# A change to a kernel

A Trainium2 kernel in raw Bass. Each change is traced through the code before it is run; then its result is given, and at the end why.

## The inputs

From the reference program:

~~~python
D_MODEL = 1024
BATCH = 1
SEQ = 256
DEPTH = 2
CHUNK = 64
HEAD_DIM = 64
N_SELF_HEADS = 12
N_DIFF_HEADS = 6
N_MEM_HEADS = 4
N_MEM = 256
SELF_WIDTH = N_SELF_HEADS * HEAD_DIM
MEM_WIDTH = N_MEM_HEADS * HEAD_DIM
IN_WIDTH = 3 * SELF_WIDTH + MEM_WIDTH
LEFT_CHUNKS = 8
BAND = (LEFT_CHUNKS + 1) * CHUNK
REL_CLIP = 128
N_REL = 2 * REL_CLIP + 1
Q_BLOCK = 128
D_FF = 2816
ROPE_THETA = 10000.0
EPS = 1e-6
NEG_INF = -1e30
N_MIXERS = 2
N_A_LAYERS = (DEPTH + 1) // 2
N_B_LAYERS = DEPTH // 2
DEPTH_2 = 1
N_MIXERS_2 = 3
N_LAYERS_A = len(range(0, DEPTH_2, N_MIXERS_2))
N_LAYERS_B = len(range(1, DEPTH_2, N_MIXERS_2))
N_LAYERS_C = len(range(2, DEPTH_2, N_MIXERS_2))
DEEPNORM_ALPHA = (2.0 * DEPTH_2) ** 0.25
DEEPNORM_BETA = (8.0 * DEPTH_2) ** -0.25
LN_EPS = 1e-5
A_HEADS = 8
A_HEAD_DIM = D_MODEL // A_HEADS
MOBA_BLOCK = 256
MOBA_TOPK = 3
MOBA_Q_CHUNK = 16
REL_BUCKETS = 32
REL_MAX_DIST = 128
B_GROUPS = 8
B_WIDTH = 2 * D_MODEL
B_CHUNK = 128
C_HEADS = 4
C_CHUNK = 64
def setup_inputs(seed=0):
    out = dict(first_inputs(seed))
    for name, value in second_inputs(seed + 1).items():
        if name != "x":
            out[name + "_2"] = value
    return out
def setup_inputs(seed=0):
    import zlib
    import numpy as np
    out = dict(_drawn_inputs(seed))
    spreads = {}
    factors = {'mem_norm': 6.696,
     'mem_q_norm': 8.0,
     'mem_k_norm': 8.0,
     'a_q_norm': 4.641,
     'a_k_norm': 6.18,
     'b_q_norm': 2.953,
     'b_k_norm': 2.827,
     'b_lambda_k1': 2.8,
     'b_lambda_k2': 2.752,
     'b_subln': 3.146,
     'moe_b_router_2': 2.833,
     'moe_b_gate_up_2': 8.0,
     'moe_b_down_2': 8.0}
    for name, (base, spread) in spreads.items():
        noise = np.random.default_rng([zlib.crc32(name.encode()), seed]).standard_normal(out[name].shape)
        drawn = base * np.exp(spread * noise) if base else spread * noise
        out[name] = __import__('jax').numpy.asarray(drawn.astype(out[name].dtype))
    for name, factor in factors.items():
        out[name] = (out[name] * factor).astype(out[name].dtype)
    return out
~~~

## The kernel

This version passes the check below. Parts that the changes do not touch are left out, as marked.

~~~python
from contextlib import ExitStack
import math
import numpy as np
import concourse.bass as bass
from concourse import mybir
F32 = mybir.dt.float32
F32R = mybir.dt.float32r
BF16 = mybir.dt.bfloat16
I32 = mybir.dt.int32
ALU = mybir.AluOpType
ACT = mybir.ActivationFunctionType
AX = mybir.AxisListType
P = 128
D = 1024
KT = D // P
# ... lines 16 to 22 left out
N_E = 32
# ... lines 24 to 38 left out
CH = 2048
RAW = 6
CUT = 3
# ... lines 42 to 50 left out
EXPERT_C = 6
SLOTS = 64
ROUNDS = S // SLOTS
EV = ROUNDS * N_E
QUADS = N_E // 4
ROUND_C = N_E * EXPERT_C
RING = 8
PAIRS = N_E // 2
PIECES = N_E - 3
GATHERS = N_E + 2
BIAS_STEP = 3
# ... lines 62 to 68 stand in the diff
def n_diff(groups, n):
    return sum(g["diff"] for g in groups[:n + 1])
def build(nc, a, out):
    with ExitStack() as ctx:
# ... lines 73 to 78 stand in the diff
        w_lo = sb("w_lo", [P, CUT, CH], F32R, cuts)
        cuts.close()
        w_free = sb("w_free", [P, 2 * CUT, CH])
        x = sb("x", [P, TB, D])
        nat_more = sb("nat_more", [P, 2, CH])
        nat, more_raw = nat_more[:, 0, :].rearrange("p (b d) -> p b d", b=TB), nat_more[:, 1, :]
        ident = sb("ident", [P, P])
        gcol = sb("gcol", [P, 80])
        grow = sb("grow", [P, P])
        qscale = sb("qscale", [P, 4])
        stat = sb("stat", [P, 16])
        bias_parts = sb("bias_parts", [96, 2 * D], BF16)
        tables = ExitStack()
        bt = sb("bt", [P, 1024], stack=tables)
        bc = bt[:, 0:512]
        tables.close()
        router_rows = ExitStack()
        wr = sb("wr", [P, KT, N_E], stack=router_rows)
        lg_row = sb("lg_row", [P, N_E], stack=router_rows)
        router_rows.close()
        h_rows = sb("h_rows", [P, 2, 512])
        before_experts = ExitStack()
# ... lines 101 to 111 left out
        before_experts.close()
# ... lines 113 to 122 left out
        late = ExitStack()
        down_bias = sb("down_bias", [N_E, D], stack=late)
        y_part = ExitStack()
        y_hi = sb("y_hi", [P, 512], F32R, y_part)
        y_part.close()
# ... lines 128 to 142 left out
        late.close()
        router_turned = ExitStack()
        centred_T = sb("centred_T", [P, TB, KT, P], stack=router_turned)
        router_turned.close()
        turned_rows = ExitStack()
        xT_hi = sb("xT_hi", [P, KT, S], F32R, turned_rows)
        xT_lo = sb("xT_lo", [P, KT, S], F32R, turned_rows)
        ffn = ExitStack()
# ... lines 151 to 156 left out
        ffn.close()
        att = ExitStack()
# ... lines 159 to 165 left out
        att.close()
        moe, first_gain, first_bias = ExitStack(), ExitStack(), ExitStack()
        kept_0 = sb("kept_0", [P, CH], stack=moe)
        ln0_gain = sb("ln0_gain", [P, D], stack=first_gain)
        first_gain.close()
        xs_even = sb("xs_even", [P, KT, 2, SLOTS], stack=moe)
        kept_1 = sb("kept_1", [P, CH], stack=moe)
        ln0_bias = sb("ln0_bias", [P, D], stack=first_bias)
        first_bias.close()
        xs_odd = sb("xs_odd", [P, KT, 2, SLOTS], stack=moe)
        late_raw = sb("late_raw", [P, 2, CH], stack=moe)
        kept_more = sb("kept_more", [P, 2, CH], stack=moe)
# ... lines 178 to 182 left out
        up_last = xs_odd[:].rearrange("p k e s -> p (k e s)")[:, 0:512]
        m_sig, m_u, m_u_last = gate_part, up_part, up_last
        ln1_gain, ln1_bias = kept_more[:, 0, 0:D], kept_more[:, 0, D:2 * D]
        halves_of = lambda t: t.rearrange("p (k n) -> p k n", k=2)
        kept = ([halves_of(kept_0[:])[:, 0], halves_of(kept_0[:])[:, 1], halves_of(kept_1[:])[:, 0], halves_of(kept_1[:])[:, 1]],
                [kept_more[:, k // 2, (k % 2) * D:(k % 2 + 1) * D] for k in range(4)])
# ... lines 189 to 194 stand in the diff
        ps = ctx.enter_context(nc.psum_tensor("ps", [P, 8, 512], F32))
        qk_flat = qkT[:].rearrange("p a b -> p (a b)")
        rel_rows = probT[:].rearrange("p a b c -> p (a b c)")
        strip = more_raw.rearrange("p (h w) -> p h w", h=8)
        strip_b = nat[:, 0, :].rearrange("p (h w) -> p h w", h=4)
        mem = prob[:].rearrange("p a b c -> p (a b c)").rearrange("p (b d) -> p b d", b=TB)
        ext = nc.dram_tensor("ext", (3, 12, 512), F32)
        raw_loaded = [sem(f"raw_loaded{i}") for i in range(RAW)]
        hi_made, lo_made, chunk_used = sem("hi_made"), sem("lo_made"), sem("chunk_used")
# ... lines 204 to 259 left out
        slot_loaded = [sem(f"slot_loaded{k}") for k in range(RING)]
        block = ctx.enter_context(nc.Block())
        c_ffn1 = lambda i: i * LAYER_C
        c_kv = lambda i: i * LAYER_C + FFN_C
        c_in = lambda i: c_kv(i) + KV_C
        c_out = lambda i: c_in(i) + IN_C
        c_ffn2 = lambda i: c_out(i) + OUT_C
        c_moba = 2 * LAYER_C
        c_moba_out = c_moba + MOBA_IN_C
# ... lines 269 to 278 stand in the diff
        strip_parts = [w[:, (c_out(0) + 2) % CUT, :].rearrange("p (h w) -> p h w", h=8) for w in (w_hi, w_lo)]
        T_FFN1, T_MEM, T_MIX, T_O, T_FFN2 = range(5)
        t_of = lambda i, which: 4 * i + which - (i == 0 and which == T_FFN2)
        t_moba, t_moe = 9, 10
        n_of = lambda i, which: 4 * i + (which if which < 3 else 3)
        normed_of = lambda i, which: 2 * i + which - T_MEM
# ... lines 285 to 323 left out
        def _(sp):
            def load_chunk(c, src, laps=0, shape=None):
                if not isinstance(laps, int) or c + LAP * laps >= RAW:
                    sp.wait_ge(lo_made, LAP * laps + (c - RAW + 1))
                dst = raw[:, c % RAW, :].rearrange("p (a n) -> p a n", a=shape)
                sp.dma_start(dst, src).then_inc(raw_loaded[c % RAW], 16)
            def ffn_chunks(c0, wg, wu, wd):
                gsrc = lambda w, j: w.rearrange("(k p) f -> p k f", p=P)[:, :, bass.ds(j * 256, 256)]
                dsrc = lambda j: wd.rearrange("(j k p) n -> j p k n", p=P, k=2)[j]
                dsl = lambda j: wd[bass.ds(j * 256, 256), :].rearrange("(k p) n -> p k n", p=P)
                if c0 == 0:
                    first = raw[:, 0, :].rearrange("p (a n) -> p a n", a=KT)
                    sp.dma_start(first[:, 0:4, :], gsrc(wg, 0)[:, 0:4, :]).then_inc(first_loaded, 16)
                    sp.dma_start(first[:, 4:8, :], gsrc(wg, 0)[:, 4:8, :]).then_inc(raw_loaded[0], 16)
# ... lines 338 to 363 left out
            def load_strips(n, dst, h0, heads):
                for h in range(heads):
                    src = bass.AP(ext, (n * 12 + h0 + h) * 512, [[1, P], [1, REL_W]])
                    sp.dma_start(dst[:, h, :], src).then_inc(strip_loaded, 16)
            tok = lambda t: t.rearrange("(b p) d -> p b d", p=P)
            rows = lambda v, n: bass.AP(v.tensor, v.offset, [[0, P], [1, n]])
# ... lines 370 to 406 left out
            product_chunks(c_moba, a["a_w_in_2"][0], range(2))
            store_rows(1, 8)
            load_strips(1, strip, 0, 8)
            product_chunks(c_moba + 4, a["a_w_in_2"][0], range(2, 6))
            product_chunks(c_moba_out, a["a_w_out_2"][0], range(2))
            def expert_chunk(part, e, j, t, laps=0):
# ... lines 413 to 424 stand in the diff
                    expert_chunk("gate_up", N_E - 1, j, t + j, laps)
                for j in range(2):
                    expert_chunk("down", N_E - 2, j, t + 4 + j, laps)
                own_rows = lambda j: a["moe_w_down_2"][0][N_E - 1, 512 * j:512 * (j + 1), :].rearrange("(p k) n -> p k n", k=4)
                sp.wait_ge(chunk_used, used_no(t + 6, laps) - RING)
                src, dst = own_rows(0), slots[(t + 6) % RING].rearrange("p (a n) -> p a n", a=4)
                sp.dma_start(dst[:, 0:2, :], src[:, 0:2, :]).then_inc(ahead_rows, 16)
                sp.dma_start(dst[:, 2:4, :], src[:, 2:4, :]).then_inc(slot_loaded[(t + 6) % RING], 16)
                sp.wait_ge(chunk_used, used_no(t + 7, laps) - RING)
                src, dst = own_rows(1), slots[(t + 7) % RING].rearrange("p (a n) -> p a n", a=4)
                sp.dma_start(dst[:, 0:2, :], src[:, 0:2, :]).then_inc(first_rows, 16)
# ... lines 436 to 448 stand in the diff
                sp.dma_start(halves_of(t[:]), whole_rows(0)[:, 2 * h:2 * h + 2, :]).then_inc(kept_loaded[0], 16)
            sp.wait_ge(lo_made, MOE_C0 - RAW + 2)
            expert_chunk("gate_up", 0, 0, 0)
            sp.wait_ge(scored, u_moba + 4)
            expert_chunk("gate_up", 0, 2, 2)
            expert_chunk("gate_up", 0, 3, 3)
            sp.wait_ge(lo_made, MOE_C0 - RAW + 4)
            expert_chunk("gate_up", 0, 1, 1)
            sp.wait_ge(o_made, u_moba + 4)
            sp.dma_start(ln0_gain[:], rows(a["ln_g_2"][0, 0], D)).then_inc(moe_loaded, 16)
            sp.dma_start(ln0_bias[:], rows(a["ln_b_2"][0, 0], D)).then_inc(moe_loaded, 16)
            sp.dma_start(masks[:], a["c_masks"]).then_inc(moe_loaded, 16)
            sp.dma_start(wr[:], a["moe_w_router_2"][0].rearrange("(k p) e -> p k e", p=P)).then_inc(moe_loaded, 16)
            sp.dma_start(lg_row[:], rows(a["moe_b_router_2"][0], N_E)).then_inc(moe_loaded, 16)
            sp.dma_start(kept_more[:].rearrange("p a (k n) -> p (a k) n", k=2), whole_rows(1)).then_inc(kept_loaded[1], 16)
# ... lines 464 to 473 stand in the diff
            sp.wait_ge(crowd_made, 1)
            more = sp.value_load(crowd_i[0:1, 0:1], min_val=0, max_val=ROUNDS - 1)
            for e in range(1, LOOP_S[0]):
                step_loads(e, e)
            with sp.Fori(0, LOOPS) as it:
                for s in LOOP_S:
# ... lines 480 to 482 left out
            def more_loads(r):
                laps = round_laps(r)
                for j in range(4):
                    expert_chunk("gate_up", 0, j, j, laps)
# ... lines 487 to 495 left out
            sp.wait_ge(chunk_used, ROUND_C * more + (MOE_C0 + KEPT_T[1] + 1))
# ... lines 497 to 547 left out
        def _(sc):
            def cut(c, laps=0):
                sc.wait_ge(raw_loaded[c % RAW], 16 * (c // RAW + 1) + 16 * laps)
                if c >= CUT:
                    sc.wait_ge(chunk_used, c + 1 + LAP * laps - CUT)
                sc.activation(w_hi[:, c % CUT, :], raw[:, c % RAW, :], ACT.Copy).then_inc(hi_made, 1)
# ... lines 554 to 616 left out
            def project(g0, c0, order, dst, heads_of=None, before_read=None, turned=()):
                for n, col in enumerate(order):
# ... lines 619 to 633 left out
                    sc.wait_ge(chunk_used, c + 2)
# ... lines 635 to 662 left out
            def attend(u0, groups, later_tiles=None, ending=None):
# ... lines 664 to 692 left out
                def remainder():
                    sc.wait_ge(ext_stored, 16)
                    if u0 == 0:
                        sc.wait_ge(heads_ready, 4)
                        sc.wait_ge(chunk_used, c_out(0))
# ... lines 698 to 795 left out
            for r, name, n in ((64, "mem_q_norm", 2), (66, "mem_k_norm", 2), (68, "a_q_norm", 1), (69, "a_k_norm", 1)):
                sc.dma_start(grow[r:r + n, :].rearrange("i (h d) -> i h d", h=2),
                             bass.AP(a[name].tensor, a[name].offset, [[HD, n], [0, 2], [1, HD]])).then_inc(rows_loaded, 16)
            sc.dma_start(grow[70:78, :], a["ln_b_2"][0, 0].rearrange("(k p) -> k p", p=P)).then_inc(rows_loaded, 16)
            sc.wait_ge(eps_made, 2)
            for i in range(2):
# ... lines 802 to 804 left out
                if i == 0:
# ... lines 806 to 808 left out
                    sc.activation(w_hi[:, 0, 0:CH // 2], raw[:, 0, 0:CH // 2], ACT.Copy).then_inc(first_hi, 1)
                    turn(0, gain0[T_FFN1], 0, range(1, 2))
                    sc.wait_ge(raw_loaded[0], 16)
                    sc.activation(w_hi[:, 0, CH // 2:CH], raw[:, 0, CH // 2:CH], ACT.Copy).then_inc(hi_made, 1)
# ... lines 813 to 821 left out
                sc.wait_ge(chunk_used, c_kv(i) + 2)
# ... lines 823 to 853 left out
            def read_gate(t, laps):
                sc.wait_ge(chunk_used, used_no(t, laps))
# ... lines 856 to 864 left out
            def outputs(e, par, t, laps, bank=2):
                sc.wait_ge(pickT_made, e + 1)
                sc.wait_ge(chunk_used, used_no(t, laps))
                sc.activation(y_hi[:], ps[:, bank, :], ACT.Identity, scale=slot_gate[:, par:par + 1]).then_inc(y_hi_made, 1)
            def step(base, s, laps):
                e, t = base + s, step_t(s)
# ... lines 871 to 877 stand in the diff
                gate_rows(e)
                turned_picks(e, 0)
                sc.wait_ge(m_act_made, e + 1)
                read_gate(t + 3, laps)
                gate_rows(e + 1, 0)
                sc.wait_ge(m_gu_made, e + 2)
                outputs(e, 0, t + 5, laps)
                sc.wait_ge(scattered, r + 1)
                turned_picks(e + 1, 1)
            def last_outputs(r):
                outputs(N_E * r + N_E - 1, 1, step_t(N_E - 2) + 7, round_laps(r), 0)
# ... lines 889 to 919 left out
        def _(ve):
            def cut(c, laps=0):
                ve.wait_ge(hi_made, c + 1 + LAP * laps)
                ve.tensor_tensor(w_lo[:, c % CUT, :], raw[:, c % RAW, :], w_hi[:, c % CUT, :].bitcast(F32),
                                 ALU.subtract).then_inc(lo_made, 1)
            def cut_half(c, h):
                cols = slice(h * CH // 2, (h + 1) * CH // 2)
                ve.wait_ge(hi_made, c + 1)
                ins = ve.tensor_tensor(w_lo[:, c % CUT, cols], raw[:, c % RAW, cols], w_hi[:, c % CUT, cols].bitcast(F32),
# ... lines 929 to 955 left out
            def ffn_step(g, c, slot, laps=0):
                by_block = lambda t: t.rearrange("p (f s) -> p f s", f=2)
                over = row_scale[:].unsqueeze(1).to_broadcast([P, 2, S])
                own = gated[:, slot, :]
                ve.wait_ge(chunk_used, c + 1 + LAP * laps)
                ve.tensor_tensor(by_block(own), by_block(ps[:, 2 * slot, :]), over, ALU.mult).then_inc(gate_scaled, 1)
                ve.wait_ge(sig_made, g + 1)
                ve.tensor_tensor(own, own, sig[:, slot, :], ALU.mult).then_inc(gated_made, 1)
                ve.wait_ge(gated_made, 2 * g + 1)
                ve.tensor_tensor(by_block(own), by_block(own), over, ALU.mult).then_inc(gated_made, 1)
                ve.wait_ge(gated_made, 2 * g + 2)
                ve.wait_ge(chunk_used, c + 2 + LAP * laps)
# ... lines 968 to 971 left out
            def ffn_phase(f, c0, others=(), last=None, first_tile=None):
# ... lines 973 to 997 left out
                for h in range(2):
                    if h and first_tile:
                        first_tile()
                    ve.wait_ge(*((down_half, 2 * f + 2), (chunk_used, c0 + FFN_C))[h])
# ... lines 1002 to 1004 left out
            def project(g0, c0, n_groups, add=None, heads_of=None, stats=None, before_heads=None, before_second=None,
                        after_cuts=None, outs_before=0, bank0=4, first_tile=None):
                for n in range(n_groups):
# ... lines 1008 to 1029 left out
                    if n == n_groups - 1:
                        for b in range(TB):
                            if b and first_tile:
                                first_tile()
                            ve.wait_ge(*((out_half, outs_before + 1), (chunk_used, c + 2))[b])
# ... lines 1035 to 1042 left out
                    ve.wait_ge(chunk_used, c + 2)
# ... lines 1044 to 1053 left out
            def head_norms(i, n):
                def step(ins):
                    ins.then_inc(head_step, 1)
                    head_steps[0] += 1
# ... lines 1058 to 1086 left out
                if i == 1 and n > 1:
# ... lines 1088 to 1101 left out
                    h0, h1 = slice(0, HD // 2), slice(HD // 2, HD)
# ... lines 1103 to 1106 left out
            def attend(u0, groups):
# ... lines 1108 to 1115 left out
                def follow(n):
# ... lines 1117 to 1126 left out
                    if g["diff"]:
                        m, keys = n_diff(groups, n), slice(0, g["nk"] * P)
# ... lines 1129 to 1140 left out
                def outputs(n):
                    g, u, p = groups[n], u0 + n, (u0 + n) % 2
                    k, dv = g["n"], g["dv"]
                    if turned_out:
                        ve.wait_ge(o_hi, s0 + n + 1)
                        src = ps[:, 6 + p, 0:k * dv].rearrange("p (t q) -> p t q", q=P)
                        ve.tensor_tensor(turned_outputs(xT_lo, u, g), src, turned_outputs(xT_hi, u, g).bitcast(F32),
                                         ALU.subtract).then_inc(o_made, 1)
                        return
                    ve.wait_ge(pv_done, u + 1)
                    dst = nat[:, g["b"], g["o"]:g["o"] + k * dv]
                    src = ps[:, 6 + p, 0:k * dv]
                    if g["diff"]:
                        ve.tensor_copy(dst, src).then_inc(o_made, 1)
                    else:
                        ve.tensor_tensor(heads(dst, k), heads(src, k),
                                         soft[:, p, 8:12].unsqueeze(2).to_broadcast([P, k, dv]), ALU.mult).then_inc(o_made, 1)
# ... lines 1158 to 1167 left out
                def remainder():
# ... lines 1169 to 1174 left out
                    for n in range(len(groups) + 1):
# ... lines 1176 to 1179 left out
                        if n:
                            outputs(n - 1)
# ... lines 1182 to 1185 left out
                def moba_values():
                    outputs(0)
                    follow(2)
                    lead(3)
                    outputs(1)
                    follow(3)
                    outputs(2)
                    outputs(3)
# ... lines 1194 to 1207 left out
            def first_layer_norm(b):
# ... lines 1209 to 1213 left out
                def centre(b):
                    ve.wait_ge(moe_loaded, MOE_LOADS)
                    for h in range(2):
                        cols = slice(512 * h, 512 * (h + 1))
# ... lines 1218 to 1224 left out
            def norm_rows(b, h):
                ve.wait_ge(rstd_made, TB * 8 + b + 1)
                ve.wait_ge(rows_turned, 2 * b + h + 1)
                cols = slice(512 * h, 512 * (h + 1))
                ve.scalar_tensor_tensor(out=x[:, b, cols], in0=x[:, b, cols], scalar=stat[:, 6 + b:7 + b],
                                        in1=ln0_bias[:, cols], op0=ALU.mult, op1=ALU.add).then_inc(rows_normed, 1)
            def last_layer_norm(more):
# ... lines 1232 to 1255 left out
                for h in range(2):
                    cols = slice(512 * h, 512 * (h + 1))
# ... lines 1258 to 1278 left out
            def step(ins):
                ins.then_inc(trig_step, 1)
                t[0] += 1
                ve.wait_ge(trig_step, t[0])
# ... lines 1283 to 1320 left out
            for i in range(2):
                kind = ("rel", "diff")[i]
                if i == 0:
                    turn(0, gain0[T_FFN1], 0, range(1))
                    ve.wait_ge(first_hi, 1)
                    ve.tensor_tensor(w_lo[:, 0, 0:CH // 2], raw[:, 0, 0:CH // 2], w_hi[:, 0, 0:CH // 2].bitcast(F32),
# ... lines 1327 to 1329 left out
                    ve.tensor_tensor(w_lo[:, 0, CH // 2:CH], raw[:, 0, CH // 2:CH], w_hi[:, 0, CH // 2:CH].bitcast(F32),
# ... lines 1331 to 1360 left out
                own = (t_of(i, T_FFN2), gain0[T_FFN2] + 8 * i, 4 - 4 * i)
                project(g_out(i), c_out(i), 2, add=1.0, outs_before=i, bank0=4 * i, first_tile=lambda: turn(*own, range(1)))
                turn(*own, range(1, 2))
                cut_half(c_ffn2(i) + 1, 1)
                turn(*own, range(2, 4))
# ... lines 1366 to 1380 left out
            def picks(par, e):
                slots = iota_row[:, 0:SLOTS].unsqueeze(1).to_broadcast([P, 2, SLOTS])
                for b in range(TB):
                    ins = ve.tensor_tensor(pick[:, par, b, :].rearrange("p (e s) -> p e s", e=2), slots,
                                           place[:, b, bass.ds(e, 2)].unsqueeze(2).to_broadcast([P, 2, SLOTS]),
                                           ALU.is_equal)
                ins.then_inc(picked, 1)
            def bias_rows(e_in_round):
                ve.tensor_tensor(sel[:], ones[0:96, 0:SLOTS].unsqueeze(1).to_broadcast([96, 4, SLOTS]),
                                 onehot96[:, bass.ds(e_in_round, 4)].unsqueeze(2).to_broadcast([96, 4, SLOTS]),
# ... lines 1391 to 1422 left out
            def quad_gates(e):
                ve.tensor_copy(quad_gate[:], gate[:, :, bass.ds(e, 4)]).then_inc(quad_gates_made, 1)
            def gathered_rows(n, bank, pair, k0, blocks):
                ve.wait_ge(gathered, n + 1)
                ve.tensor_copy(xs[pair % 2][:, k0:k0 + blocks].rearrange("p k e s -> p (k e s)"),
                               ps[:, bank, 0:2 * SLOTS * blocks]).then_inc(xs_made, 1)
            def read_up(t, laps, to=up_part):
                ve.wait_ge(chunk_used, used_no(t, laps))
# ... lines 1431 to 1441 left out
            def outputs(e, par, bank=2):
                ve.wait_ge(y_hi_made, e + 1)
                ve.scalar_tensor_tensor(out=y_lo[:], in0=ps[:, bank, :],
                                        scalar=slot_gate[:, par:par + 1], in1=y_hi[:].bitcast(F32),
                                        op0=ALU.mult, op1=ALU.subtract).then_inc(y_lo_made, 1)
# ... lines 1447 to 1465 left out
            def first_step(r):
                n, g = N_E * r, GATHERS * r
                if not isinstance(r, int):
                    ve.wait_ge(pickT_turned, n)
                if not isinstance(r, int):
                    bias_rows(0)
                picks(0, n)
                if isinstance(r, int):
                    crowds()
                for j in range(4):
                    if j == 2 and isinstance(r, int):
# ... lines 1477 to 1480 left out
                if isinstance(r, int):
                    later_places()
                if isinstance(r, int):
                    gates()
                quad_gates(n)
                if not isinstance(r, int):
                    gathered_rows(g + 4, 3, 1, 0, 4)
            def step(base, e0, s, laps, r, gathers_here=False):
                e = base + s
                read_up(step_t(s) - 1, laps)
                activations(e)
                if gathers_here:
                    gathered_rows(4, 3, 1, 0, 4)
                if s % 2 and s < PIECES:
                    ve.wait_ge(pickT_turned, e + 1)
                    picks(((s + 3) // 2) % 2, e + 3)
                if s % 4 == 3:
                    quad_gates(e + 1)
                if s < PIECES:
                    gathered_rows(e + 2 * r + 5, 3, (s + 3) // 2, 4 * ((s + 3) % 2), 4)
                if s % 4 == 2:
                    bias_rows(e0 + s + 2)
                outputs(e, s % 2)
            def last_two(r):
                e, t, laps = N_E * r + N_E - 2, step_t(N_E - 2), round_laps(r)
# ... lines 1506 to 1509 left out
                outputs(e, 0)
# ... lines 1511 to 1518 left out
            def another_round(r):
                outputs(N_E * r - 1, 1, 0)
# ... lines 1521 to 1534 left out
            outputs(N_E * more + N_E - 1, 1, 0)
            last_layer_norm(more)
        @block.tensor
        def _(pe):
# ... lines 1539 to 1578 left out
            def ffn_in(c, bank, laps=0):
                pe.wait_ge(lo_made, c + 1 + LAP * laps)
                s = c % CUT
                for f in range(2):
                    for k in range(KT):
                        w = slice(k * 256 + f * P, k * 256 + (f + 1) * P)
                        ins = three(ps[:, bank, f * S:(f + 1) * S], w_hi[:, s, w], w_lo[:, s, w],
                                    xT_hi[:, k, :], xT_lo[:, k, :], k == 0, k == KT - 1)
                ins.then_inc(chunk_used, 1)
            def ffn_in_by_tiles(c, bank, t, rest):
                pe.wait_ge(*((lo_made, c + 1) if t else (first_lo, 1)))
                s = c % CUT
                for k in range(KT):
# ... lines 1592 to 1596 left out
                    for f in range(2):
                        o = ps[:, bank, f * S:(f + 1) * S]
                        w = slice(k * 256 + f * P, k * 256 + (f + 1) * P)
# ... lines 1600 to 1603 left out
                ins.then_inc(chunk_used, 1)
            def ffn_out(c, slot, g, first=False, last=False, laps=0, x_ahead=None):
                pe.wait_ge(act_lo, g + 1)
                pe.wait_ge(lo_made, c + 1 + LAP * laps)
                s = c % CUT
                def rows(b, k, h):
                    l = slice(k * S + b * P, k * S + (b + 1) * P)
                    w = slice(k * D + h * 512, k * D + (h + 1) * 512)
                    return three(ps[:, 4 + 2 * b + h, :], a_hi[:, slot, l], a_lo[:, slot, l],
                                 w_hi[:, s, w], w_lo[:, s, w], first and k == 0, last and k == 1)
                if not last:
# ... lines 1615 to 1617 left out
                    ins.then_inc(chunk_used, 1)
# ... lines 1619 to 1629 left out
                rows(1, 1, 1).then_inc(chunk_used, 1)
            def ffn_phase(f, c0, t, ahead=None, rest=None, x_ahead=None):
# ... lines 1632 to 1635 left out
                def step(slot, c, laps, first, g):
                    if not first:
                        pe.wait_ge(act_made, g - 1)
                    ffn_in(c, 2 * slot, laps)
                    ffn_in(c + 1, 2 * slot + 1, laps)
                    ffn_out(c + 2, 1 - slot, g - 1, first=first, laps=laps)
# ... lines 1642 to 1650 left out
            def out_rows(g0, c0, n, h, b, ks=range(4)):
                g, c = g0 + n, c0 + 2 * n + h
                pe.wait_ge(lo_made, c + 1)
                s = c % CUT
                for k in ks:
                    kk = 4 * h + k
                    w = slice(k * 512, (k + 1) * 512)
                    l = slice(b * P, (b + 1) * P)
# ... lines 1659 to 1661 left out
            def project_out(g0, c0, u0, n_groups, done, x_ahead=None):
# ... lines 1663 to 1666 left out
                out_rows(g0, c0, 0, 1, 0).then_inc(chunk_used, 1)
                for h in range(2):
# ... lines 1669 to 1677 left out
                    ins.then_inc(chunk_used, 1)
            def turned_rows(n, h, t, rest):
                g, c = g_moba + n, c_moba + 2 * n + h
                pe.wait_ge(lo_made, c + 1)
                s, bank = c % CUT, 4 + 2 * (g % 2)
                by_block = [(k, m) for k in range(4) for m in range(4)]
                by_tile = [(k, m) for m in range(4) for k in range(4)]
                for k, m in by_block if n == 0 and h == 0 else by_tile:
# ... lines 1686 to 1691 left out
                    w = slice(k * 512 + m * P, k * 512 + (m + 1) * P)
# ... lines 1693 to 1696 left out
                ins.then_inc(chunk_used, 1)
# ... lines 1698 to 1705 left out
            def project(g0, c0, n_groups, t, between=None, bank0=4, half=False, x_ahead=None, first=0):
                for n in range(first, n_groups):
# ... lines 1708 to 1710 left out
                    for h in range(2):
                        c = c0 + 2 * n + h
                        pe.wait_ge(lo_made, c + 1)
                        s = c % CUT
                        for b in range(TB):
                            for k in range(4):
# ... lines 1717 to 1721 left out
                                w = slice(k * 512, (k + 1) * 512)
                                l = slice(b * P, (b + 1) * P)
# ... lines 1724 to 1727 left out
                        ins.then_inc(chunk_used, 1)
# ... lines 1729 to 1746 left out
            def attend(u0, groups, kind, w):
                turned_out, s0 = not groups[-1]["diff"], 8 if u0 == u_moba else 0
                def scores(n):
# ... lines 1750 to 1765 left out
                    for pair in ((0, 1), (2, 3)):
                        for h in pair:
                            qt, kt, half = g["qk"][h]
                            rows = slice(0, P) if half is None else slice(half * HD, (half + 1) * HD)
                            ins = pe.matmul(at(h), qkT[rows, qt, q0:q0 + P], qkT[rows, kt, 0:nk], start=True,
                                            stop=not g["bias"])
                        for h in pair:
                            if g["bias"]:
# ... lines 1774 to 1781 left out
                                else:
                                    row = strip[:, h0 + h, m0:m0 + nk] if h0 < 8 else strip_b[:, h, m0:m0 + nk]
                                    ins = pe.matmul(at(h), flip[:], row, start=False, stop=True)
                    ins.then_inc(scored, 1)
                def values(n):
# ... lines 1787 to 1795 left out
                    for h in range(g["n"]):
                        row = 2 * h if g["diff"] else h
                        for k in range(g["nk"]):
                            col = (h * g["nk"] + k) * P
                            ins = pe.transpose(ps[:, 4 + col // 512, col % 512:col % 512 + P],
                                               prob[:, p, row, k * P:(k + 1) * P], ident[:])
                    ins.then_inc(probT_turned, 1)
                def outputs(n):
                    g, u, p = groups[n], u0 + n, (u0 + n) % 2
                    pe.wait_ge(probT_made, u + 1)
                    if n >= 2:
                        pe.wait_ge(o_made, u - 1)
                    where, v0 = g["v"]
                    v = kvm if where == "kvm" else pr_view(kind)
                    dv = g["dv"]
                    if turned_out:
                        side = P // dv
                        for t in range(g["n"] // side):
                            for k in range(g["nk"]):
                                for j in range(side):
                                    h = side * t + j
                                    col = (h * g["nk"] + k) * P
                                    ins = pe.matmul(ps[j * dv:(j + 1) * dv, 6 + p, t * P:(t + 1) * P],
                                                    v[:, k, v0 + h * dv:v0 + (h + 1) * dv],
                                                    probT[:].rearrange("p a b c -> p (a b c)")[:, col:col + P],
                                                    start=k == 0, stop=k == g["nk"] - 1)
                        ins.then_inc(pv_done, 1)
                        return
                    for h in range(g["n"]):
                        for k in range(g["nk"]):
                            col = (h * g["nk"] + k) * P
                            ins = pe.matmul(ps[:, 6 + p, h * dv:(h + 1) * dv],
                                            probT[:].rearrange("p a b c -> p (a b c)")[:, col:col + P],
                                            v[:, k, v0 + h * dv:v0 + (h + 1) * dv], start=k == 0,
                                            stop=k == g["nk"] - 1)
                    ins.then_inc(pv_done, 1)
# ... lines 1832 to 1837 left out
                def first_rows_out(b, ks=range(4)):
# ... lines 1839 to 1842 left out
                    if b == 0 and ks[-1] == 3:
                        ins.then_inc(chunk_used, 1)
                def remainder(later_tiles=None, first_block=None):
                    for n in range(len(groups)):
# ... lines 1847 to 1863 left out
                        outputs(n)
# ... lines 1865 to 1873 left out
                def moba_values():
                    values(1)
                    pe.wait_ge(proj_read, last)
                    outputs(0)
                    scores(3)
                    outputs(1)
                    values(2)
                    first_rows_out(1)
                    outputs(2)
# ... lines 1883 to 1885 left out
                    outputs(3)
# ... lines 1887 to 1969 left out
            project(g_moba, c_moba, 6, t_moba, between, first=4)
# ... lines 1971 to 2007 left out
            pe.wait_ge(masks_cut, 1)
            counts = ps[:, 3, 0:3 * N_E]
            pe.matmul(counts[:, 0:N_E], before_bf, chosen[:, 0, :], start=True, stop=True)
            pe.matmul(counts[:, N_E:2 * N_E], ones_bf, chosen[:, 0, :], start=True, stop=False)
            pe.matmul(counts[:, N_E:2 * N_E], before_bf, chosen[:, 1, :], start=False, stop=True)
            pe.matmul(counts[:, 2 * N_E:3 * N_E], ones_bf, chosen[:, 0, :], start=True, stop=False)
# ... lines 2014 to 2021 stand in the diff
                ins.then_inc(gathered, 1)
            def scatter(last=None):
                for y in (y_hi, y_lo):
                    if last is not None:
                        pe.wait_ge((y_lo_made, y_hi_made)[y is y_hi], last)
                    for b in range(TB):
                        for h in range(2):
                            ins = pe.matmul(ps[:, 4 + 2 * b + h, :], pickT[halves[h], b * P:(b + 1) * P], y[halves[h], :],
                                            start=False, stop=False, skip_group_check=True)
                            if last is not None and y is y_lo:
                                ins.then_inc(last_scattered, 1)
                return ins
            def bias(bank, col, s):
                for h in range(2):
# ... lines 2036 to 2042 stand in the diff
                            w = slots[t % RING][:, k * CH + bank * D + h * 512:k * CH + bank * D + (h + 1) * 512]
                            ins = pe.matmul(ps[halves[h], bank, :], left(2 * j + k), w, start=False,
                                            stop=j == 3 and k == 1)
                ins.then_inc(chunk_used, 1)
            own = lambda i: m_u.rearrange("p (t h s) -> p t h s", t=4, h=2)[:, i % 4, i // 4, :]
            last_own = lambda i: m_u_last.rearrange("p (t h s) -> p t h s", t=4, h=2)[:, i % 4, i // 4, :]
            def down_rows(t, j, laps, r, in_parts=False, own=own, bank=2, in_halves=False):
                if t in KEPT_T:
                    pe.wait_ge(kept_loaded[j], (32, 16)[j])
                elif in_halves:
                    pe.wait_ge(ahead_rows, 16 * (r + 1))
                elif not in_parts:
                    pe.wait_ge(slot_loaded[t % RING], loaded_no(t, laps, r))
                for k in range(4):
                    if in_halves and k == 2:
                        pe.wait_ge(slot_loaded[t % RING], loaded_no(t, laps, r))
                    if in_parts and k in (0, 2):
                        pe.wait_ge((first_rows, third_row)[k // 2], 16 * (r + 1))
                    elif in_parts and k == 3:
                        pe.wait_ge(slot_loaded[t % RING], loaded_no(t, laps, r))
                    row = kept[j][k] if t in KEPT_T else slots[t % RING][:, k * D:(k + 1) * D]
                    for h in range(2):
                        ins = pe.matmul(ps[halves[h], bank, :], own(4 * j + k), row[:, h * 512:(h + 1) * 512],
                                        start=j == 0 and k == 0, stop=j == 1 and k == 3)
                ins.then_inc(chunk_used, 1)
# ... lines 2068 to 2072 left out
            def turn_picks(base4, s):
                pe.wait_ge(quad_gates_made, base4 + s // 4 + 1)
                for b in range(TB):
                    own = pick[:, (s // 2) % 2, b, SLOTS * (s % 2):SLOTS * (s % 2 + 1)]
                    for half in halves:
                        pe.matmul(ps[half, 3, b * P:(b + 1) * P], own, ident[:], start=True, stop=True)
                for half in halves:
                    for b in range(TB):
                        own = pick[:, (s // 2) % 2, b, SLOTS * (s % 2):SLOTS * (s % 2 + 1)]
                        ins = pe.matmul(ps[half, 3, S:S + 1], own, quad_gate[:, b, s % 4:s % 4 + 1],
                                        start=b == 0, stop=b == 1)
                ins.then_inc(pickT_turned, 1)
            def first_step(r):
                g, left = GATHERS * r, lambda i: xs[0][:, i, 0, :]
                pe.wait_ge(sel_made, QUADS * r + 1)
                bias(0, 0, 0)
                bias(1, D, 0)
                if isinstance(r, int):
# ... lines 2091 to 2093 left out
                if isinstance(r, int):
                    pe.wait_ge(crowd_made, 1)
                gather(3, 0, 2, 2)
                if isinstance(r, int):
                    residual(1, 0)
                for j in range(4):
                    pe.wait_ge(xs_made, g + j + 1)
                    gate_up_rows(left, j, j, 0, r)
                    if j < 2:
                        if isinstance(r, int):
                            pe.wait_ge(rows_normed, 4)
                        gather(2 + j, 0, 4 + 2 * j, 2)
                    if j == 2 and not isinstance(r, int):
# ... lines 2107 to 2122 left out
            def step(base, base4, s, laps, r, down_bias_here=False, gather_here=False, residuals_here=False):
                e, t = base + s, step_t(s)
                left = lambda i: xs[((s + 1) // 2) % 2][:, i, (s + 1) % 2, :]
                pe.wait_ge(xs_made, e + 2 * r + (4 if gather_here else 5))
                pe.wait_ge(gate_read, e + 1)
                turn_rows(gate_part, 3)
                pe.wait_ge(up_read, e + 1)
                turn_rows(up_part, 2)
                if s % 4 == 3:
# ... lines 2132 to 2143 stand in the diff
                        gather(3, 1, 0, 4)
                if gather_here:
                    pe.wait_ge(xs_made, 5)
                if s < PIECES:
                    pe.wait_ge(picked, 2 * base4 + (s + 3) // 2 + 1)
                    pe.wait_ge(pickT_made, e + 1)
                    gather(3, (s + 3) // 2, 4 * ((s + 3) % 2), 4)
                if down_bias_here:
# ... lines 2152 to 2158 stand in the diff
                if residuals_here:
                    residual(0, 1)
                    residual(1, 1)
                pe.wait_ge(y_lo_made, e + 1)
                scatter()
            def last_two(r):
                e, s, t, laps = N_E * r + N_E - 2, N_E - 2, step_t(N_E - 2), 0
                left = lambda i: xs[((s + 1) // 2) % 2][:, i, (s + 1) % 2, :]
# ... lines 2167 to 2172 left out
                gate_up_rows(left, t, 0, laps, r)
                pe.wait_ge(m_g_made, e + 1)
                turn_picks(QUADS * r, s)
                for j in range(1, 4):
                    gate_up_rows(left, t + j, j, laps, r)
                pe.wait_ge(pickT_made, e + 1)
                turn_picks(QUADS * r, s + 1)
                pe.wait_ge(m_act_made, e + 1)
                down_rows(t + 4, 0, laps, r)
# ... lines 2182 to 2185 left out
                down_rows(t + 5, 1, laps, r)
                pe.wait_ge(m_act_made, e + 2)
                down_rows(t + 6, 0, laps, r, own=last_own, bank=0, in_halves=True)
                pe.wait_ge(y_lo_made, e + 1)
                scatter().then_inc(scattered, 1)
                down_rows(t + 7, 1, laps, r, True, last_own, 0)
                scatter(last=e + 2)
            def first_round():
                for s in range(LOOP_S[0]):
# ... lines 2195 to 2208 stand in the diff
            first_step(0)
            more = pe.value_load(crowd_i[0:1, 0:1], min_val=0, max_val=ROUNDS - 1)
            first_round()
            with pe.If(more > 0):
                with pe.Fori(1, more + 1) as r:
                    another_round(r)
NAMES = ["x", "mem", "positions", "ffn1_norm", "ffn1_w_gate", "ffn1_w_up", "ffn1_w_down", "mix_norm", "mem_norm",
# ... lines 2216 to 2218 left out
         "ln_g_2", "ln_b_2", "moe_w_router_2", "moe_b_router_2", "moe_w_gate_up_2", "moe_b_gate_up_2",
# ... lines 2220 to 2257 left out
~~~

## The check

Each version is built for the chip and then run in the instruction-level simulator with its race detector on. The run must end, and the outputs must be finite and agree with the reference within bounds. A version can fail by a data race, a semaphore race, a deadlock, NaN or inf, wrong values, a read of memory that it has not written, or a refusal by the build. The simulator fills memory that was never written with NaN and refuses most reads of bytes that still belong to an earlier tile.

## Change 1, to the kernel above

~~~diff
--- before.py
+++ after.py
@@ -62,7 +62,7 @@
 KEPT_E = N_E - 3
 LOOP_S = range(5, 9)
 LOOPS = (N_E - 8) // 4
-KEPT_T = (4 + EXPERT_C * KEPT_E + 1, 4 + EXPERT_C * KEPT_E + 2)
+KEPT_T = (4 + EXPERT_C * KEPT_E + 2, 4 + EXPERT_C * KEPT_E + 3)
 REL_W = 256
 def is_key(kind, tile):
     return tile >= 8 if kind == "moba" else 6 <= tile < 12 or tile >= 14
@@ -73,6 +73,9 @@
         sem = lambda name: ctx.enter_context(nc.semaphore(name))
         def sb(name, shape, dt=F32, stack=ctx):
             return stack.enter_context(nc.sbuf_tensor("sb_" + name, shape, dt))
+        ring_stack = ExitStack()
+        ring_space = sb("ring_space", [P, 2 * RAW, CH], stack=ring_stack)
+        ring_stack.close()
         raw = sb("raw", [P, RAW, CH])
         cuts = ExitStack()
         w_hi = sb("w_hi", [P, CUT, CH], F32R, cuts)
@@ -189,6 +192,8 @@
         slots = [t.rearrange("p a n -> p (a n)") for t in (
             raw[:, 0:2, :], raw[:, 2:4, :], late_raw[:], nat_more[:], raw[:, 4:6, :], w_free[:, 0:2, :], w_free[:, 2:4, :],
             w_free[:, 4:6, :])]
+        slot_pairs = {k: ring_space[:, 4 * k:4 * k + 4, :].rearrange("p a n -> p (a n)") for k in range(3)}
+        pair_at = {0: 0, 4: 1, 6: 2}
         moe.close()
         turned_rows.close()
         halves = (slice(0, SLOTS), slice(SLOTS, P))
@@ -269,10 +274,12 @@
         round_laps = lambda r: (ROUND_C // RING) * r
         step_t = lambda s: 4 + EXPERT_C * s
         used_no = lambda t, laps: MOE_C0 + t + 1 + RING * laps
-        def loaded_no(t, laps, r):
-            left_out = [k for k in KEPT_T if k % RING == t % RING]
-            n = t // RING + 1 - len([k for k in left_out if k < t]) + laps
-            return 16 * n + 16 * (ROUND_C // RING - len(left_out)) * r
+        def alone(t):
+            return t % 2 == 0 or t % RING == 3 or t < RING or (t - 4) % EXPERT_C in (2, 3) or t >= step_t(N_E - 2)
+        def loaded_no(t, quads, r):
+            own = [k for k in range(t % RING, ROUND_C, RING) if alone(k) and k not in KEPT_T]
+            in_quad = 3 if t % 2 == 0 or t % RING == 3 else 1
+            return 16 * len([k for k in own if k <= t]) + 16 * in_quad * quads + 16 * (len(own) - (t % RING == 5)) * r
         g_kv, g_in, g_out = (lambda i: 8 * i), (lambda i: 8 * i + 1), (lambda i: 8 * i + 6)
         g_moba, g_moba_out = 16, 22
         u_layer, u_moba = (lambda i: 8 * i), 16
@@ -413,12 +420,20 @@
                 if part == "down":
                     src = a["moe_w_down_2"][0][bass.ds(e, 1), 512 * j:512 * (j + 1), :].rearrange("e (p k) n -> p (e k) n", p=P)
                 else:
-                    src = a["moe_w_gate_up_2"][0][bass.ds(e, 1), 256 * j:256 * (j + 1), :].rearrange(
-                        "e (p k) n -> p (e k) n", p=P)
+                    src = a["moe_w_gate_up_2"][0][bass.ds(e, 1), 512 * (j // 2):512 * (j // 2 + 1), :].rearrange(
+                        "e (p q k) n -> p q (e k) n", p=P, q=2)[:, j % 2]
                 if t >= RING or not isinstance(laps, int):
                     sp.wait_ge(chunk_used, used_no(t, laps) - RING)
                 dst = slots[t % RING].rearrange("p (a n) -> p a n", a=4 if part == "down" else 2)
                 sp.dma_start(dst, src).then_inc(slot_loaded[t % RING], 16)
+            def gate_up_pair(e, j, t, laps=0):
+                if t % RING not in pair_at:
+                    expert_chunk("gate_up", e, j, t, laps)
+                    expert_chunk("gate_up", e, j + 1, t + 1, laps)
+                    return
+                src = a["moe_w_gate_up_2"][0][bass.ds(e, 1), 256 * j:256 * (j + 2), :].rearrange("e (p k) n -> p (e k n)", p=P)
+                sp.wait_ge(chunk_used, used_no(t + 1, laps) - RING)
+                sp.dma_start(slot_pairs[pair_at[t % RING]], src).then_inc(slot_loaded[t % RING], 16)
             def last_loads(laps=0):
                 t = step_t(N_E - 2)
                 for j in range(4):
@@ -436,13 +451,13 @@
                 sp.dma_start(dst[:, 2:3, :], src[:, 2:3, :]).then_inc(third_row, 16)
                 sp.dma_start(dst[:, 3:4, :], src[:, 3:4, :]).then_inc(slot_loaded[(t + 7) % RING], 16)
             def step_loads(e, s, laps=0, first=0):
+                t = step_t(s)
                 if first == 0:
-                    expert_chunk("gate_up", e + 1, 0, step_t(s), laps)
+                    gate_up_pair(e + 1, 0, t, laps)
                     for j in range(2):
-                        if step_t(s) + 1 + j not in KEPT_T:
-                            expert_chunk("down", e, j, step_t(s) + 1 + j, laps)
-                for j in range(max(1, first), 4):
-                    expert_chunk("gate_up", e + 1, j, step_t(s) + 2 + j, laps)
+                        if t + 2 + j not in KEPT_T:
+                            expert_chunk("down", e, j, t + 2 + j, laps)
+                gate_up_pair(e + 1, 2, t + 4, laps)
             whole_rows = lambda j: a["moe_w_down_2"][0][KEPT_E, 512 * j:512 * (j + 1), :].rearrange("(p k) n -> p k n", k=4)
             sp.wait_ge(chunk_used, c_moba)
             for h, t in enumerate((kept_0, kept_1)):
@@ -464,10 +479,10 @@
             sp.wait_ge(lo_made, MOE_C0)
             expert_chunk("gate_up", 1, 0, 4)
             sp.wait_ge(chunk_used, MOE_C0 - 1)
-            expert_chunk("down", 0, 0, 5)
+            expert_chunk("gate_up", 1, 1, 5)
             sp.wait_ge(chunk_used, MOE_C0)
-            expert_chunk("down", 0, 1, 6)
-            expert_chunk("gate_up", 1, 1, 7)
+            expert_chunk("down", 0, 0, 6)
+            expert_chunk("down", 0, 1, 7)
             sp.wait_ge(logits_done, 1)
             sp.dma_start(down_bias[:], a["moe_b_down_2"][0]).then_inc(down_bias_loaded, 16)
             step_loads(0, 0, first=2)
@@ -871,7 +886,7 @@
                 read_gate(t - 1, laps)
                 gate_rows(e)
                 turned_picks(e, s % 2)
-                outputs(e, s % 2, t + 2, laps)
+                outputs(e, s % 2, t + 3, laps)
             def last_two(r):
                 e, t, laps = N_E * r + N_E - 2, step_t(N_E - 2), round_laps(r)
                 read_gate(t - 1, laps)
@@ -2014,8 +2029,8 @@
             pe.matmul(counts[:, 2 * N_E:3 * N_E], ones_bf, chosen[:, 1, :], start=False, stop=True).then_inc(crowd_done, 1)
             def gather(bank, pair, k0, blocks):
                 for m in range(blocks):
-                    j, odd = divmod(k0 + m, 2)
-                    w = slice(2 * j * P + odd, 2 * (j + 1) * P, 2)
+                    j, row = divmod(k0 + m, 4)
+                    w = slice(4 * j * P + row, 4 * (j + 1) * P, 4)
                     for b in range(TB):
                         ins = pe.matmul(ps[:, bank, 2 * SLOTS * m:2 * SLOTS * (m + 1)], x[:, b, w], pick[:, pair % 2, b, :],
                                         start=b == 0, stop=b == 1)
@@ -2036,7 +2051,8 @@
                     pe.matmul(ps[halves[h], bank, :], sel[:, s % 4, :],
                               bias_parts[:, col + 512 * h:col + 512 * (h + 1)], start=True, stop=False)
             def gate_up_rows(left, t, j, laps, r):
-                pe.wait_ge(slot_loaded[t % RING], loaded_no(t, laps, r))
+                if alone(t) and (t != 5 or isinstance(r, int)):
+                    pe.wait_ge(slot_loaded[t % RING], loaded_no(t, laps, r))
                 for k in range(2):
                     for bank in range(2):
                         for h in range(2):
@@ -2132,12 +2148,13 @@
                     pe.wait_ge(sel_made, base4 + (s + 1) // 4 + 1)
                 bias(0, 0, s + 1)
                 bias(1, D, s + 1)
-                gate_up_rows(left, t, 0, laps, r)
+                for j in range(2):
+                    gate_up_rows(left, t + j, j, laps, r)
                 pe.wait_ge(m_g_made, e + 1)
                 turn_picks(base4, s)
                 pe.wait_ge(m_act_made, e + 1)
                 for j in range(2):
-                    down_rows(t + 1 + j, j, laps, r)
+                    down_rows(t + 2 + j, j, laps, r)
                     if gather_here and j == 0:
                         pe.wait_ge(picked, 2)
                         pe.wait_ge(pickT_made, 1)
@@ -2152,7 +2169,7 @@
                     pe.wait_ge(pickT_made, e + 1)
                     pe.wait_ge(xs_made, e + 2 * r + 6)
                     turn_gates()
-                for j in range(1, 4):
+                for j in range(2, 4):
                     gate_up_rows(left, t + 2 + j, j, laps, r)
                 if down_bias_here:
                     add_down_bias()
@@ -2195,14 +2212,14 @@
                     step(0, 0, s, 0, 0, s == BIAS_STEP, s == 0, s == 0)
                 with pe.Fori(0, LOOPS) as it:
                     for s in LOOP_S:
-                        step(4 * it, it, s, 3 * it, 0)
+                        step(4 * it, it, s, it, 0)
                 step(0, 0, N_E - 3, 0, 0)
                 last_two(0)
             def another_round(r):
                 first_step(r)
                 with pe.Fori(0, N_E // 8 - 1) as it:
                     for s in range(8):
-                        step(N_E * r + 8 * it, QUADS * r + 2 * it, s, 6 * it, r)
+                        step(N_E * r + 8 * it, QUADS * r + 2 * it, s, 2 * it, r)
                 for s in range(N_E - 8, N_E - 2):
                     step(N_E * r, QUADS * r, s, 0, r)
                 last_two(r)
~~~

### Trace

1. The diff, hunk by hunk:
   - KEPT_T becomes 4+6*29+2 = 180 and 181 (was 179, 180).
   - `ring_space`, [P, 12, 2048] F32, is opened and closed ahead of `raw`.
   - `slot_pairs` and `pair_at` view it.
   - `alone` is new, and `loaded_no` is rewritten around it.
   - `expert_chunk` sources change, and `gate_up_pair` writes two slots with one DMA, counted on the first slot's semaphore.
   - `step_loads` uses the order gate_up 0, 1, down 0, 1, gate_up 2, 3.
   - The opening loads of slots 5 to 7 are relabelled.
   - ACT `outputs` waits for t+3.
   - `gather` takes columns with step 4.
   - `gate_up_rows` skips some waits.
   - PE `step` is reordered, and its laps argument becomes quads (`it`, `2 * it`).

2. Addresses. `raw` takes 6 chunks of 8 KiB. `w_hi` and `w_lo` take 3 each, close, and `w_free` takes their 6. So `ring_space` 0:6 is `raw` and 6:12 is `w_free`. Pair 0 is 0:4 = `raw[0:4]` = slots 0, 1. Pair 1 is 4:8 = `raw[4:6]` and `w_free[0:2]` = slots 4, 5. Pair 2 is 8:12 = `w_free[2:6]` = slots 6, 7. Slots 2 and 3 are `late_raw` and `nat_more`, which are not adjacent, and 2 is absent from `pair_at`. The 96 KiB coincide with existing bytes, so the peak does not grow.

3. Do weight rows and gathered columns agree? The single load's "(p q k)" with q=2, k=2 puts row 512*(j//2)+4p+2*(j%2)+k in slot j. The pair's "(p k)" with k=4 puts row 256*j+4p+k across two slots: the first slot holds k=0,1 and the second k=2,3, the same layout. `gather` block i takes columns 512*(i//4)+i%4+4p, 128 of them. `left(2*j+k)` for j=1, k=0 is block 2, row 4p+2. For j=2 it is block 4, row 512+4p. All match. The pair source merges a size-1 `e` with k and n, as "(e k)" already did; each partition reads one 32 KiB run, and both sides hold 8192 elements.

4. Could the new columns be gathered before normalisation? `norm_rows` works in halves of 512 columns. Blocks 0 to 3 covered columns 0 to 511 before, and still do; each block now spans half 0 rather than a part of it. Blocks 4 to 7 lie in half 1 and follow `pe.wait_ge(rows_normed, 4)`. The wait for the first gather is on left-out lines, but blocks 0 and 1 need the same half-0 pieces as before. No new need arises.

5. Which chunks skip a wait? A chunk is not `alone` when it is odd, in slot 1, 5 or 7, has (t-4)%6 in 1, 5, and lies in 8..183. Its partner t-1 sits in slot 0, 4 or 6, exactly `pair_at`. Step 0: t=4, 5 are single; 8, 9 form pair 0; 9 skips. Step 1: t=10, 11 are slots 2, 3 and single; 14, 15 are pair 2. Step 2: 16, 17 pair 0; 20, 21 pair 1. Step 29: 178, 179 single, 180, 181 kept, 182, 183 pair 2. From 184 all are single. PE has always just waited on the partner's DMA count, which covers both halves.

6. Counts in round 0. Chunk 13 in slot 5 is a down: own up to 13 is [5, 13], giving 32, and two loads were made. Chunks 21 and 29 increment slot 4's semaphore. Chunk 37 gives 48. In the loop, four steps are 24 chunks, three per slot, whose (t-4)%6 runs over 1, 3, 5 on odd slots: one down. So `in_quad` 1 is right for 1, 5, 7, and 3 for the rest. At it=5, printed chunk 37 stands for 157: 3+5 = 8 loads. The list [5,13,37,61,85,109,133,157] has eight. The loop ends at chunk 177, clear of the tail exceptions.

7. Later rounds. `more_loads` calls `step_loads` on left-out lines; chunks 0 to 3 are single in print. If step 0 uses the default `first`, chunk 4 goes through `gate_up_pair`, so slot 5 loses its single load of chunk 5. PE skips the wait at t = 5 for non-int r, and the round coefficient drops by one for slot 5. Round 1, chunk 13: the true count is len(own)+1; the formula gives 2+len(own)-1, equal. Kept chunks 180 and 181 leave `own` for slots 4 and 5 in every round. The body of eight steps is two quads, so `2 * it` fits.

8. Overwrite hazards. `gate_up_pair` waits `used_no(t + 1, laps) - RING`. For t=8 that is MOE_C0+2, both chunks 0 and 1 consumed. For t=20 it is MOE_C0+14, chunks 12 and 13 consumed. A semaphore's next increment is thus issued only after PE passed its previous wait, also on slot 5, where 13 and 37 are separated by many such waits. SP keeps laps in `used_no`; only PE switched to quads, and PE's laps feed `loaded_no` alone in the printed step.

9. Deadlock by the stricter wait? Loading t needs chunk t-7 used, whose own load was issued earlier. PE consumes in the order t, t+1, t+2, t+3, t+4, t+5, the loading order. The opening loads 5 to 7 keep their `chunk_used` guards for the same bytes, so the relabelling does not touch `w_hi` or `w_lo` too soon.

10. Consumers on ACT and DVE. PE now finishes down 1 as chunk t+3, and ACT waits exactly that before reading bank 2. `read_gate(t - 1)` and `read_up(step_t(s) - 1)` still name the last gate_up chunk. In `last_two`, gate_up is t..t+3 and down t+4, t+5, with unchanged `outputs(..., t + 5)`. The early j=1 writes banks 0 and 1 after `gate_read` and `up_read` waits, while `turn_picks` uses bank 3. It reads xs blocks 2, 3. At s=1 the wait is 6 = 4+1+1, all of pair 1; at s=0 it is 4, all of pair 0.

11. Kept rows: step 29's `down_rows(t + 2 + j)` gives 180 and 181, which hit KEPT_T with j 0 and 1. `step_loads` skips the same two, and SP's final guard, MOE_C0+182, follows both reads.

12. The riskiest new access is the unwaited read of slot 5 or 7 filled by a pair DMA. It is closed by the partner's `slot_loaded` wait immediately before on PE, and its overwrite by the t+1 guard. The counts, layout and reordered waits agree. What remains is the builder's acceptance of the merged source pattern and the unprinted later-round loads. The forecast is that the check passes.

Verdict before the run: it passes the check (chance of passing: 89 in 100).

### Result

The version read memory that it had not written, or went out of bounds.

~~~text
RuntimeError: Attempt to read data for sbuf tensor sb_raw (id: 7) accessed memory that's potentially conflicting with
  - sb_ring_space (line 75, 
~~~

## Trying a fix

The message, cut after "line 75,", refuses a read through `sb_raw`, id 7, because its bytes conflict with `sb_ring_space`; line 75 is the `return` in `sb`. `gate_up_pair` writes through `slot_pairs`, views of `ring_space`, while `gate_up_rows` reads the same bytes through `slots`, whose slots 0, 1 and 4 are views of `raw`. The likely first read is chunk 8, slot 0. The change set this off by giving the pair destination its own tensor. Slots 5 to 7 have the same slip through `w_free`. Equal addresses do not suffice: ring writers and readers need one tensor. Aliasing only `slots` might do, but allocating `ring_space` after `raw` and the cuts also follows the handover by which `w_free` already replaced `w_hi` and `w_lo`.

~~~diff
--- before.py
+++ after.py
@@ -74,13 +74,11 @@
         def sb(name, shape, dt=F32, stack=ctx):
             return stack.enter_context(nc.sbuf_tensor("sb_" + name, shape, dt))
-        ring_stack = ExitStack()
-        ring_space = sb("ring_space", [P, 2 * RAW, CH], stack=ring_stack)
-        ring_stack.close()
-        raw = sb("raw", [P, RAW, CH])
         cuts = ExitStack()
+        raw = sb("raw", [P, RAW, CH], stack=cuts)
         w_hi = sb("w_hi", [P, CUT, CH], F32R, cuts)
         w_lo = sb("w_lo", [P, CUT, CH], F32R, cuts)
         cuts.close()
-        w_free = sb("w_free", [P, 2 * CUT, CH])
+        ring_space = sb("ring_space", [P, 2 * RAW, CH])
+        w_free = ring_space[:, RAW:2 * RAW, :]
         x = sb("x", [P, TB, D])
         nat_more = sb("nat_more", [P, 2, CH])
@@ -191,5 +189,5 @@
                 [kept_more[:, k // 2, (k % 2) * D:(k % 2 + 1) * D] for k in range(4)])
         slots = [t.rearrange("p a n -> p (a n)") for t in (
-            raw[:, 0:2, :], raw[:, 2:4, :], late_raw[:], nat_more[:], raw[:, 4:6, :], w_free[:, 0:2, :], w_free[:, 2:4, :],
+            ring_space[:, 0:2, :], ring_space[:, 2:4, :], late_raw[:], nat_more[:], ring_space[:, 4:6, :], w_free[:, 0:2, :], w_free[:, 2:4, :],
             w_free[:, 4:6, :])]
         slot_pairs = {k: ring_space[:, 4 * k:4 * k + 4, :].rearrange("p a n -> p (a n)") for k in range(3)}
~~~

Single loads, pair loads and every ring read now go through `ring_space`, so no pair is read under another tensor's name. The space is still 12 chunks, 96 KiB per partition, at the old addresses, and the guards are unchanged. The risks are a left-out late use of `raw`, a left-out use of `w_free` that a view cannot serve, and a count fault in later rounds that the refusal hid. These are smaller than the evidence for the cure. Chance of passing: 84 in 100.

The patched version passed the check.

The run confirms that ring accesses under one tensor name clear the refusal, but the patched version was not run on a chip. The patch only quiets the check: the printed addresses, waits and DMAs stay the same, and the pair loads are kept. The forecast's "every ring read now go through `ring_space`" is false, and so is its claim for the single loads: slots 2 and 3 remain `late_raw[:]` and `nat_more[:]`, which no pair load writes. No run tested the `w_free` view alone.

## Why change 1 failed

The deciding rule comes from the check's statement: most reads are refused when their bytes still belong to another tensor, here `ring_space`. Before the change, each printed load of an expert chunk into the ring used the same `slots` view that was read. By the code, only the checker objects: the pair DMA's bytes are the ones meant to be read, and the tensor engine waits on `slot_loaded` of the pair's first slot. Chip behaviour: not run.

The trace in hindsight. Step 2 has the addresses right but stopped short. It closed with "The 96 KiB coincide with existing bytes, so the peak does not grow". Equal addresses were taken as enough; whose name the bytes carry at the read was never asked.

The printed code showed it: the write goes to `slot_pairs[pair_at[t % RING]]`, the read to `slots[t % RING]`, and these come from separate `sb(...)` calls.

Step 12 repeated the error: it named pair-filled slots as the riskiest access and took them as closed by the semaphore wait and the overwrite guard, which order the accesses but do not change the owner. It picked slots 5 and 7, while slot 0 is likely met first.

Of the other deciding steps, 3, 5 and 8 hold on layout, skipped waits and overwrite guards. The patched version leaves those lines as they were.

To carry over. When a change writes through a second allocation that shares bytes with another tensor, check for every such write which tensor name the next read of those bytes uses, as well as the address and the semaphore.
